# A change to a kernel

A Trainium2 kernel in raw Bass. Each change is traced through the code before it is run; then its result is given, and at the end why.

## The inputs

From the reference program:

~~~python
D_MODEL = 2048
BATCH = 1
SEQ = 256
DEPTH = 1
DEC_BATCH = 8
DEC_SEQ = 4
PAST_LEN = 2048
PAGE_SIZE = 128
D_MIX = D_MODEL
D_MLSTM = D_MIX // 2
N_HEADS = 4
HEAD_DIM = D_MLSTM // N_HEADS
D_CONV = D_MIX - D_MLSTM
CONV_WIDTH = 31
D_FF = 5632
CHUNK = 64
EPS = 1e-6
FFN_RES = 0.5
D_IN = 4 * D_MLSTM + 2 * D_CONV + 2 * N_HEADS
kernel_name = "hymba_mlstm_conformerconv_macaron_step"
_drawn_inputs = setup_inputs
def setup_inputs(seed: int = 0) -> dict:
    key = jax.random.key(seed)
    ks = iter(jax.random.split(key, 40))
    nrm = lambda shape, s: jax.random.normal(next(ks), shape, jnp.float32) * s
    gain = lambda shape: 1.0 + nrm(shape, 0.05)
    Lr = DEPTH
    b_f = jnp.broadcast_to(jnp.linspace(3.0, 6.0, N_HEADS, dtype=jnp.float32), (Lr, N_HEADS)) + nrm((Lr, N_HEADS), 0.01)
    return {
        "x_prompt": nrm((BATCH, SEQ, D_MODEL), 1.0),
        "x_sample": nrm((DEC_BATCH, DEC_SEQ, D_MODEL), 1.0),
        "state_mlstm_C": nrm((Lr, DEC_BATCH, N_HEADS, HEAD_DIM, HEAD_DIM), 0.1),
        "state_mlstm_n": nrm((Lr, DEC_BATCH, N_HEADS, HEAD_DIM), 0.1),
        "state_mlstm_m": nrm((Lr, DEC_BATCH, N_HEADS), 1.0),
        "state_conv": nrm((Lr, DEC_BATCH, CONV_WIDTH - 1, D_CONV), 0.5),
        "g_ffn1_pre": gain((Lr, D_MODEL)),
        "w_ffn1_gate": nrm((Lr, D_MODEL, D_FF), D_MODEL ** -0.5),
        "w_ffn1_up": nrm((Lr, D_MODEL, D_FF), D_MODEL ** -0.5),
        "w_ffn1_down": nrm((Lr, D_FF, D_MODEL), D_FF ** -0.5),
        "g_ffn1_post": gain((Lr, D_MODEL)),
        "g_mix_pre": gain((Lr, D_MODEL)),
        "w_in": nrm((Lr, D_MODEL, D_IN), D_MODEL ** -0.5),
        "b_igate": nrm((Lr, N_HEADS), 0.1),
        "b_fgate": b_f,
        "w_dw": nrm((Lr, CONV_WIDTH, D_CONV), CONV_WIDTH ** -0.5),
        "b_dw": nrm((Lr, D_CONV), 0.02),
        "g_conv_ln": gain((Lr, D_CONV)),
        "b_conv_ln": nrm((Lr, D_CONV), 0.02),
        "w_out": nrm((Lr, D_MIX, D_MODEL), D_MIX ** -0.5),
        "g_mix_post": gain((Lr, D_MODEL)),
        "g_ffn2_pre": gain((Lr, D_MODEL)),
        "w_ffn2_gate": nrm((Lr, D_MODEL, D_FF), D_MODEL ** -0.5),
        "w_ffn2_up": nrm((Lr, D_MODEL, D_FF), D_MODEL ** -0.5),
        "w_ffn2_down": nrm((Lr, D_FF, D_MODEL), D_FF ** -0.5),
        "g_ffn2_post": gain((Lr, D_MODEL)),
    }
def setup_inputs(seed=0):
    import zlib
    import numpy as np
    out = dict(_drawn_inputs(seed))
    spreads = {}
    factors = {'b_dw': 3.473, 'b_conv_ln': 7.614, 'g_ffn2_post': 3.455}
    for name, (base, spread) in spreads.items():
        noise = np.random.default_rng([zlib.crc32(name.encode()), seed]).standard_normal(out[name].shape)
        drawn = base * np.exp(spread * noise) if base else spread * noise
        out[name] = __import__('jax').numpy.asarray(drawn.astype(out[name].dtype))
    for name, factor in factors.items():
        out[name] = (out[name] * factor).astype(out[name].dtype)
    return out
~~~

## The kernel

This version passes the check below. Parts that the changes do not touch are left out, as marked.

~~~python
from contextlib import ExitStack
import concourse.bass as bass
import concourse.mybir as mybir
import numpy as np
F32 = mybir.dt.float32
F32R = mybir.dt.float32r
ALU = mybir.AluOpType
ACT = mybir.ActivationFunctionType
AX_X = mybir.AxisListType.X
P = 128
D_MODEL = 2048
D_FF = 5632
SEQ = 256
NB, NT = 8, 4
NS = NB * NT
TOK = SEQ + NS
H, DH = 4, 256
DC = DH // P
# ... lines 19 to 23 left out
XC = D_MODEL // P
CC = D_CONV // P
CH = 8
# ... lines 27 to 39 left out
LAST_BANK = 5
# ... lines 41 to 46 left out
EARLY_P, EARLY_T = FFN_PIECES, FFN_TILES
HEAD_P, HEAD_T = EARLY_P + XC // CH, EARLY_T + 1
OUT_P, OUT_T = EARLY_P + H * HEAD_TILES * XC // CH, EARLY_T + H * HEAD_TILES
# ... lines 50 to 57 left out
R_BM, R_EM, R_WI, R_GK, ROWS = 0, TOK, 2 * TOK, 2 * TOK + NS, 3 * TOK + NS
PADT = 1 + SEQ + NB * (1 + NT)
# ... lines 60 to 68 left out
GATE_M = 32
TAP_PAIRS = (4, 3, 3, 4)
TAPS_FROM = (13, 10, 10, 10)
LATE = (2, 0, 0, 3)
QUERY_AT = ((16, 4), (14, 1), (14, 1), (16, 1))
ATTEND_AT = ((17, 5), (15, 5), (15, 5), (17, 5))
# ... lines 75 to 80 stand in the diff
        for n, kind in enumerate(("a0", "b0", "a1", "b1")):
            if (h, kind) != EARLY:
# ... lines 83 to 105 left out
class Chain:
    def __init__(self, eng, sem):
        self.eng, self.sem, self.base, self.k, self.i, self.per = eng, sem, 0, 0, None, 0
    def link(self, ins):
        ins.then_inc(self.sem, 1)
        self.k += 1
        self.eng.wait_ge(self.sem, at(self.base + self.k, self.per, self.i))
    def enter(self, i, per):
        self.base, self.k, self.i, self.per = self.base + self.k, 0, i, per
    def leave(self, times):
        assert self.k == self.per, (self.k, self.per)
        self.base, self.k, self.i, self.per = self.base + self.per * times, 0, None, 0
def hybrid_layer_kernel(nc, stream, x_in, vecs, gate_w, gate_vec, c_in, n_in, conv_in,
                        y_out, cp_out, np_out, cs_out, ns_out, m_out, conv_out):
    with ExitStack() as ctx:
        def sb(name, shape, dt=F32):
            return ctx.enter_context(nc.sbuf_tensor(name, shape, dt))
        def sem(name):
            return ctx.enter_context(nc.semaphore(name))
# ... lines 125 to 131 left out
        ident = sb("ident", [P, P])
# ... lines 133 to 142 left out
        arena = [-(-nc.sbuf_base // 32) * 32]
        pad_bytes = -(-4 * PADT // 32) * 32
        def place(name, shape, dt=F32, where=None):
            t = nc.alloc_sbuf_tensor_at(name, shape, dt, offset=where if where is not None else arena[0])
            if where is None:
                arena[0] += -(-4 * int(np.prod(shape[1:])) // 32) * 32
            return t
        xl_at = arena[0]
        xl = place("xl", [P, XC, TOK], F32R)
        row_copy = nc.dram_tensor("row_copy", [H, ROWS], F32, kind="Internal").ap()
# ... lines 153 to 160 left out
        arena[0] = mix_at
        mh = place("mh", [P, D_MLSTM // P, TOK], F32R)
        ml = place("ml", [P, D_MLSTM // P, TOK], F32R)
        qkvo = place("qkvo", [P, 4, DC, TOK])
        yc = place("yc", [P, CC, TOK])
        c_at = arena[0]
        C = place("C", [P, NB, DC, DH])
        lfb = place("lfb", [H, PADT], F32, c_at)
        lfm = place("lfm", [H, PADT], F32, c_at + pad_bytes)
        igp = place("igp", [H, PADT], F32, c_at + 2 * pad_bytes)
# ... lines 171 to 173 left out
        bc = place("bc", [P, 2, ROWS])
        vtok = place("vtok", [P, 2, DH])
        k4 = place("k4", [P, DH], F32R)
        v4 = place("v4", [P, DH], F32R)
        vs = place("vs", [P, DH])
        wt = place("wt", [P, SEQ + P + NS])
        st = place("st", [P, SEQ + P + NS])
        col = place("col", [P, 6, H])
        qw = place("qw", [P, DC, 2, NS])
        assert arena[0] <= y_end, (arena, y_end)
        arena[0] = y_end
        gt = place("gt", [H, 5, TOK], F32, arena[0])
        vm_at = arena[0]
# ... lines 187 to 193 stand in the diff
        upad = place("upad", [P, 2, UP_W])
        prod_at = arena[0]
# ... lines 196 to 202 stand in the diff
        n0 = place("n0", [P, H, DC, NB])
        nns = place("nns", [P, H, DC, NB])
# ... lines 205 to 211 stand in the diff
        sel = place("sel", [P, NS + H])
        gv = place("gv", [H, 2 + NB])
        mout = place("mout", [H, 1 + NB])
# ... lines 215 to 221 stand in the diff
        bank = [psum[:, i, :] for i in range(8)]
# ... lines 223 to 246 left out
        dve_chain, pool_chain = sem("dve_chain"), sem("pool_chain")
        pads_ready, gf_ready, az_ready, e_ready, ln_ready = (sem("pads_ready"), sem("gf_ready"), sem("az_ready"),
                                                             sem("e_ready"), sem("ln_ready"))
        args_ready, rows_ready, m_ready = sem("args_ready"), sem("rows_ready"), sem("m_ready")
        rows_stored, bc_landed = sem("rows_stored"), [sem(f"bc_landed{n}") for n in range(2)]
# ... lines 252 to 256 left out
        tr_done, dec_hi, dec_lo, vm_ready, tr_evicted = (sem("tr_done"), sem("dec_hi"), sem("dec_lo"),
                                                         sem("vm_ready"), sem("tr_evicted"))
        kv4_ready = sem("kv4_ready")
        qw_ready, den_ready = sem("qw_ready"), sem("den_ready")
        qc_done, qc_evicted, cu_done, cu_evicted = (sem("qc_done"), sem("qc_evicted"), sem("cu_done"),
                                                    sem("cu_evicted"))
# ... lines 263 to 274 left out
        old_first, y_second, x_first, x_second = (sem("old_first"), sem("y_second"), sem("x_first"),
# ... lines 276 to 281 stand in the diff
        turned, late_turned = sem("turned"), sem("late_turned")
# ... lines 283 to 286 left out
        def padded(row, k):
            if k == 0:
                return row[:, 1:1 + SEQ]
            return row[:, 1 + SEQ:PADT].rearrange("h (b t) -> h b t", b=NB)[:, :, 1:1 + NT]
        def resets(row):
            return row[:, 1 + SEQ:PADT].rearrange("h (b t) -> h b t", b=NB)[:, :, 0:1]
        def compact(row, k):
# ... lines 294 to 301 stand in the diff
        def conv_b(h, j):
# ... lines 303 to 362 left out
        def _(pe):
# ... lines 364 to 530 left out
            def to_token_major(h):
# ... lines 532 to 535 left out
                for j, src in enumerate((2, 1)):
                    for c in range(DC):
                        mm = pe.transpose(bank[7][:, (2 * j + c) * P:(2 * j + c + 1) * P],
# ... lines 539 to 542 left out
                for t in range(2):
                    for c in range(DC):
                        mm = pe.transpose(bank[5][:, (2 * t + c) * P:(2 * t + c + 1) * P],
                                          qkvo[:, 2, c, t * P:(t + 1) * P], ident[:, :])
                mm.then_inc(tr_done, 1)
            def scores(h):
                pe.wait_ge(tile_evicted, tile_of(h, "q1") + 1)
                pe.wait_ge(dec_lo, h + 1)
# ... lines 551 to 555 left out
                for c in range(DC):
                    mm = pe.matmul(bank[7][:, SEQ + P:SEQ + P + NS], kv4[:, 0, c, :], q[:, c, SEQ:TOK],
                                   start=(c == 0), stop=(c == DC - 1))
                mm.then_inc(sc_done, 1)
            def query_memory(h):
# ... lines 561 to 564 left out
                    pe.wait_ge(ln_t, CC)
                for r in range(NB // Q_GROUP):
# ... lines 567 to 573 stand in the diff
            def denominators(h):
                pe.wait_ge(st_ready, h + 1)
                pe.wait_ge(sums_ready, h + 1)
                out = bank[7]
                pe.matmul(out[:, 0:P], ones[:, :], st[:, 0:P], start=True, stop=False, skip_group_check=True)
                pe.matmul(out[:, P:TOK], ones[:, :], scr[:, 4, P:TOK], start=False, stop=True, skip_group_check=True)\
                    .then_inc(num_done, 1)
            def attend(h):
                pe.wait_ge(tr_evicted, h + 1)
                pe.wait_ge(sums_ready, h + 1)
                pe.wait_ge(qc_evicted, h + 1)
                for e in range(DC):
                    out = bank[5 + e]
                    cols = slice(e * P, (e + 1) * P)
                    pe.matmul(out[:, 0:SEQ], vtok[:, 0, cols], st[:, 0:SEQ], start=True, stop=False,
                              skip_group_check=True)
                    pe.matmul(out[:, P:SEQ], vtok[:, 1, cols], st[:, SEQ:SEQ + P], start=False, stop=True,
# ... lines 591 to 607 stand in the diff
                else:
                    pe.wait_ge(late_turned, h)
                for t in range(2):
                    for c in range(DC):
                        mm = pe.transpose(bank[6][:, (2 * t + c) * P:(2 * t + c + 1) * P],
                                          late_kv[:, h, 2 + c, t * P:(t + 1) * P], ident[:, :])
                mm.then_inc(turned, 1)
            def prompt_memory(h):
# ... lines 616 to 621 left out
                for c in range(DC):
                    for t in range(2):
                        mm = pe.matmul(out[:, c * DH:(c + 1) * DH], late_kv[:, h, 2 + t, c * P:(c + 1) * P],
                                       late_kv[:, h, t, :], start=(t == 0), stop=(t == 1))
                mm.then_inc(late_done, 1)
            def ln_mean():
                pe.wait_ge(ysum_added, 2 * H)
                pe.matmul(bank[4][:, 0:TOK], ones[:, :], ysum[:, :], start=True, stop=True).then_inc(ln_sum, 1)
# ... lines 630 to 636 stand in the diff
                    if (h, k, j) == (0, 6, 2):
                        token_columns()
# ... lines 639 to 644 left out
                    if (k, j) == ((14, 5) if h else (15, 1)):
# ... lines 646 to 654 stand in the diff
                    gate_sums()
# ... lines 656 to 660 left out
            for p in range(MIX_FROM, MIX):
# ... lines 662 to 667 left out
                for j in range(CH):
                    k = p % 2 * CH + j
                    last = multiply(T, g, j, k, xh, xl, k == 0, k == XC - 1)
                    if j == CH - 1:
                        last.then_inc(piece_done, 1)
# ... lines 673 to 681 left out
            for n in range(4 * early):
# ... lines 683 to 689 left out
                last = multiply(OUT_T + q, OUT_P + p, j, k, mh, ml, k == 0, False)
# ... lines 691 to 738 left out
        def _(act):
# ... lines 740 to 854 left out
            def down_body(g, T, tiles, n, per, i, half, sq_from, d0, norm_at):
                t = 0
                for p in range(per):
                    split_hi(g + p + LOOK, per, i)
                    if (p + 1) * CH >= (t + 1) * n:
                        if half == 1:
# ... lines 861 to 865 left out
                            if c < XC - 1:
                                act.wait_ge(tile_evicted, T + t + 1)
                                src = y[:, c, :]
                            else:
                                act.wait_ge(piece_done, g + per)
                                src = bank[LAST_BANK][:, 0:TOK]
                            act.wait_ge(ssq_added, SQ_BUFS + sq_from + c - 1)
                            if c < XC - 1:
                                act.activation(sq[:, c % 2, :], src, ACT.Square).then_inc(sq_ready, 1)
# ... lines 875 to 879 left out
                            elif c == XC - 1:
                                act.activation(y[:, c, :], src, ACT.Copy).then_inc(tile_evicted, 1)
# ... lines 882 to 889 left out
            def gate_logs():
# ... lines 891 to 893 left out
                act.activation(g_e, g_az, ACT.Exp, scale=-1.0).then_inc(e_ready, 1)
                act.wait_ge(e_ready, 1)
                act.activation(bank[4][0:H, 0:TOK], g_e, ACT.Ln, bias=ones[0:H, 0:1]).then_inc(ln_ready, 1)
            def gate_rows():
                act.wait_ge(args_ready, 1)
                for k in range(2):
# ... lines 900 to 911 stand in the diff
                    act.activation(scr[:, 2:4, :], scr[:, 5:7, :], ACT.Sigmoid).then_inc(sigb_ready, 2)
# ... lines 913 to 924 left out
            def spread_rows(h):
                act.dma_start(bc[:, h % 2, :], row_copy[h:h + 1, :].broadcast_to([P, ROWS])).then_inc(bc_landed[h % 2], 16)
            def head_part(h, k):
                if k == 6 and h:
                    act.wait_ge(cs_stored, 16 * h)
                    act.dma_start(C[:, :, :, :], c_in[h]).then_inc(c_landed, 16)
                if h >= 2 and k == 0:
                    act.wait_ge(cu_evicted, NB * (h - 1))
# ... lines 933 to 939 stand in the diff
                    if h == 0:
# ... lines 941 to 945 left out
                    act.activation(wt[:, 0:SEQ], bc[:, h % 2, R_BM:R_BM + SEQ], ACT.Exp, bias=col[:, 0, h:h + 1])
                    act.activation(wt[:, SEQ:SEQ + P], bc[:, h % 2, R_BM + P:R_BM + SEQ], ACT.Exp, bias=col[:, 2, h:h + 1])
                    act.wait_ge(cap_added, h + 1)
                    act.activation(wt[:, SEQ + P:SEQ + P + NS], wt[:, SEQ + P:SEQ + P + NS], ACT.Exp,
                                   bias=col[:, 4, h:h + 1]).then_inc(w_exp, 1)
# ... lines 951 to 958 stand in the diff
                    if h:
                        act.wait_ge(cu_done, NB * h)
                    act.wait_ge(turn_ready, 2)
# ... lines 962 to 969 stand in the diff
                        act.wait_ge(late_stored, 32 * h)
                    act.activation(vtok[:, :, :].rearrange("p t e -> p (t e)"), bank[5][:, :], ACT.Copy)\
                       .then_inc(tr_evicted, 1)
                if k == 12:
                    act.wait_ge(tr_evicted, h + 1)
# ... lines 975 to 985 stand in the diff
                    act.dma_start(cs_out[h], C[:, :, :, :]).then_inc(cs_stored, 16)
            def gate_part(h, o):
                if o in (2, 4):
# ... lines 989 to 994 left out
                    act.activation(qkvo[:, 3, e, :], scr[:, 3, :], ACT.Sigmoid).then_inc(osig_ready, 1)
                if o in ((7, 7) if h == H - 1 else (5, 7)):
                    for e in (0, 1) if h == H - 1 else ((o - 5) // 2,):
                        act.wait_ge(hm_ready, 2 * h + e + 1)
                        act.activation(mh[:, h * DC + e, :], bank[5 + e][:, 0:TOK], ACT.Copy).then_inc(hm_hi, 1)
# ... lines 1000 to 1095 left out
        def _(dve):
# ... lines 1097 to 1244 left out
            def down_body(g, T, tiles, n, per, i, half, d0):
                t = 0
                for p in range(per):
                    split_lo(g + p + LOOK, per, i)
                    if (p + 1) * CH >= (t + 1) * n:
# ... lines 1250 to 1259 left out
                        else:
                            ins = dve.tensor_tensor(out, src, out, ALU.add)
                        ins.then_inc(tile_evicted, 1)
            def evict(p):
# ... lines 1264 to 1266 left out
                src = bank[tile_bank(T)][:, 0:TOK]
                dve.wait_ge(piece_done, HEAD_P + p)
                if kind[0] == "a":
                    if h:
                        dve.wait_ge(u_ready, 2 if (h, j) == (1, 1) else 2 * h + j)
                    ins = dve.tensor_tensor(conv_a(h, j), src, rstd[:, :], ALU.mult)
                elif kind[0] == "b":
                    if h:
                        dve.wait_ge(sigb_ready, 2 * h + j)
                    ins = dve.tensor_tensor(conv_b(h, j), src, rstd[:, :], ALU.mult)
                elif kind[0] == "k":
                    ins = dve.scalar_tensor_tensor(out=qkvo[:, 1, j, :], in0=src, scalar=DH ** -0.5, in1=rstd[:, :],
                                                   op0=ALU.mult, op1=ALU.mult)
                elif kind[0] == "v":
                    ins = dve.tensor_tensor(qkvo[:, 2, j, :], src, rstd[:, :], ALU.mult)
                elif kind[0] == "q":
                    ins = dve.tensor_tensor(qkvo[:, 0, j, :], src, rstd[:, :], ALU.mult)
                else:
                    if 2 * h + j:
                        dve.wait_ge(osig_ready, 2 * h + j)
                    ins = dve.tensor_tensor(scr[:, 3, :], src, rstd[:, :], ALU.mult)
# ... lines 1288 to 1297 left out
            dve.wait_ge(pads_ready, 2)
            dve.tensor_copy(resets(igp), m0)
            dve.wait_ge(consts_ready, 1)
            dve.wait_ge(sel_zero, 1)
            for n in range(2):
# ... lines 1303 to 1309 stand in the diff
            dve.wait_ge(piece_done, HEAD_P + MIX_FROM)
            gates, raw_f, raw_i = bank[7], bank[4][0:H, 0:TOK], bank[7][0:H, 0:TOK]
            log_f, b_run = bank[4][0:H, 0:TOK], bank[tile_bank(EARLY_T)][0:H, 0:PADT]
            bm_dec = bank[4][0:H, 0:NS].rearrange("h (b t) -> h b t", b=NB)
            dve.wait_ge(gates_done, 1)
            link(dve.tensor_tensor(raw_f, gates[NS:NS + H, 0:TOK], rstd[NS:NS + H, :], ALU.mult))
            dve.tensor_scalar(g_f, raw_f, gv[:, 1:2], None, ALU.add).then_inc(gf_ready, 1)
            link(dve.tensor_tensor(raw_i, raw_i, rstd[0:H, :], ALU.mult))
            for k in range(2):
                last = dve.tensor_scalar(padded(igp, k), compact(raw_i, k), gv[:, 0:1], None, ALU.add)
            last.then_inc(gates_read, 1)
# ... lines 1321 to 1325 left out
            for row in (lfm, lfb):
                for k in range(2):
                    last = dve.scalar_tensor_tensor(out=padded(row, k), in0=compact(g_f, k), scalar=0.0,
                                                    in1=compact(log_f, k), op0=ALU.min, op1=ALU.subtract)
            link(last)
            dve.wait_ge(tile_evicted, EARLY_T + 1)
            dve.tensor_tensor_scan(b_run, one[:, :], lfb[:, :], 0.0, ALU.mult, ALU.add)
            link(dve.tensor_tensor_scan(mrun[:, :], lfm[:, :], igp[:, :], 0.0, ALU.add, ALU.max))
            for k in range(2):
# ... lines 1335 to 1346 stand in the diff
            dve.tensor_copy(mout[:, 0:1], mrun[:, SEQ:SEQ + 1])
# ... lines 1348 to 1357 stand in the diff
                acc = bank[4][:, j * SEQ:(j + 1) * SEQ]
# ... lines 1359 to 1362 left out
                else:
                    dve.wait_ge(tap_chain, n - 1)
                    ins = dve.scalar_tensor_tensor(out=out, in0=up_prompt(j, SEQ, k), scalar=w, in1=acc,
                                                   op0=ALU.mult, op1=ALU.add)
                ins.then_inc(tap_chain, 1)
            def conv_decode(h):
                for j in range(2):
# ... lines 1370 to 1377 left out
                    dve.tensor_reduce(y_dec, prod[:, :, :, :], AX_X, ALU.add).then_inc(red_ready, 1)
# ... lines 1379 to 1384 left out
            def conv_part(h, c):
                if c == TAPS_FROM[h]:
                    dve.wait_ge(u_ready, 2 * h + 2)
                    dve.wait_ge(args_ready, 1)
                    if h:
                        dve.wait_ge(cu_evicted, NB * h)
                first = TAP_PAIRS[h] * (c - TAPS_FROM[h])
                if 0 <= first < TAPS:
                    for k in range(first, min(first + TAP_PAIRS[h], TAPS)):
# ... lines 1394 to 1397 left out
            def head_part(h, k):
                late = LATE[h] > 0
                if k == 7 and h == 0:
                    dve.wait_ge(colT_done, 1)
# ... lines 1402 to 1431 stand in the diff
                    dve.wait_ge(sc_done, h + 1)
# ... lines 1433 to 1436 left out
                    n = SEQ + P
                    dve.tensor_tensor(st[:, 0:n], bank[7][:, 0:n], wt[:, 0:n], ALU.mult)
# ... lines 1439 to 1446 stand in the diff
                       .then_inc(sums_ready, 1)
                if k == (16 if late else 15):
                    dve.wait_ge(qc_done, h + 1)
                    dve.wait_ge(turn_ready, 2)
                    dve.scalar_tensor_tensor(out=qct[:, :], in0=bank[4][:, 0:DH], scalar=turn[:, 0:1], in1=vs[:, :],
                                             op0=ALU.mult, op1=ALU.add).then_inc(qc_evicted, 1)
# ... lines 1453 to 1456 left out
                if k == 15:
                    dve.wait_ge(num_done, 3 * h + 1)
                    den = bank[7][:, 0:TOK]
                    link(dve.scalar_tensor_tensor(out=scr[:, 4, :], in0=den, scalar=-1.0,
                                                  in1=bc[:, h % 2, R_EM:R_EM + TOK], op0=ALU.mult, op1=ALU.max))
                    dve.tensor_tensor(scr[:, 4, :], den, scr[:, 4, :], ALU.max).then_inc(den_ready, 1)
# ... lines 1463 to 1471 stand in the diff
                                             op1=ALU.add).then_inc(cu_evicted, 1)
                if k == 22 and late:
                    new_normaliser(h)
            def new_normaliser(h):
                dve.wait_ge(kg_ready, h + 1)
                dve.tensor_reduce(nnp[:, h, :], scr[:, 5:7, 0:SEQ], AX_X, ALU.add)
                g_st = bc[:, h % 2, R_WI:R_GK].rearrange("p (b t) -> p b t", b=NB)[:, :, NT - 1:NT]
                for c in range(DC):
                    dve.tensor_tensor(ntmp[:, c, :], n0[:, h, c, :], g_st.rearrange("p b t -> p (b t)"), ALU.mult)
                link(dve.tensor_reduce(nred[:, :, :].rearrange("p c b -> p (c b)"),
                                       scr[:, 5:7, SEQ:TOK].rearrange("p c (b t) -> p c b t", b=NB), AX_X, ALU.add))
                dve.tensor_tensor(nns[:, h, :, :], ntmp[:, :, :], nred[:, :, :], ALU.add).then_inc(nn_ready, 1)
            def gate_part(h, o):
                late = h == H - 1
                if o in ((6,) if late else (4, 6)):
                    for e in (0, 1) if late else (o // 2 - 2,):
# ... lines 1488 to 1490 left out
                        dve.tensor_tensor(head, head, qkvo[:, 3, e, :], ALU.mult).then_inc(hm_ready, 1)
                if o in ((7,) if late else (6, 8)):
                    for e in (0, 1) if late else (o // 2 - 3,):
                        dve.wait_ge(hm_hi, 2 * h + e + 1)
                        dve.tensor_tensor(ml[:, h * DC + e, :], bank[5 + e][:, 0:TOK],
                                          mh[:, h * DC + e, :].bitcast(F32), ALU.subtract).then_inc(mix_ready, 1)
# ... lines 1497 to 1575 left out
        def _(pool):
# ... lines 1577 to 1642 left out
            pool.wait_ge(pool_chain, 1)
            pool.affine_select(out=ident[:, :], in_=ident[:, :], compare_op=ALU.not_equal, fill=1.0, base=0,
                               pattern=[[-1, P]], channel_multiplier=1).then_inc(consts_ready, 1)
# ... lines 1646 to 1655 left out
            pool.dma_start(n0[:, :, :, :], n_in).then_inc(small_landed, 16)
            pool.memset(lfb[:, :], 0.0)
            pool.memset(lfm[:, :], -3.0e38)
            pool.memset(igp[:, :], 0.0)
            pool.memset(mask4[:, :, :], 1.0)
            pool.memset(one[:, :], 1.0).then_inc(pads_ready, 1)
            pool.wait_ge(pads_ready, 1)
            pool.memset(resets(one), 0.0)
            pool.memset(one[:, 0:1], 0.0)
# ... lines 1665 to 1689 stand in the diff
                for j in ((0, 1) if c == 11 else ()) if h == 0 else {7 if h == 1 else 5: (0,), 9: (1,)}.get(c, ()):
# ... lines 1691 to 1695 left out
                    a, sig = qkvo[:, 3, 0, :] if (h, f"a{j}") == EARLY else conv_a(h, j), conv_sig(h, j)
# ... lines 1697 to 1705 left out
            def head_part(h, k):
                if k == 8:
# ... lines 1708 to 1717 left out
                    for c in range(DC):
                        last = pool.tensor_tensor(scr[:, 5 + c, :], qkvo[:, 1, c, :], bc[:, h % 2, R_GK:R_GK + TOK], ALU.mult)
                    last.then_inc(kg_ready, 1)
                if k == 10:
                    pool.wait_ge(w_exp, h + 1)
                    diag = wt[:, 0:2 * SEQ - P].rearrange("p (k l) -> p k l", l=P)[:, 0:3:2, :]
                    pool.affine_select(out=diag, in_=diag, compare_op=ALU.is_ge, fill=0.0, base=0,
                                       pattern=[[0, 2], [1, P]], channel_multiplier=-1).then_inc(w_ready, 1)
# ... lines 1726 to 1809 left out
    col = lambda v: v.reshape(-1, P).T
# ... lines 1811 to 1843 left out
~~~

## The check

Each version is built for the chip and then run in the instruction-level simulator with its race detector on. The run must end, and the outputs must be finite and agree with the reference within bounds. A version can fail by a data race, a semaphore race, a deadlock, NaN or inf, wrong values, a read of memory that it has not written, or a refusal by the build. The simulator fills memory that was never written with NaN and refuses most reads of bytes that still belong to an earlier tile.

## Change 1, to the kernel above

~~~diff
--- before.py
+++ after.py
@@ -75,6 +75,9 @@
 MIX_FROM = (FIRST - 1) * XC // CH
 DVE_LO = {h + k for h in KEYS_AT[1:3] for k in (12, 13, 14, 20, 21)} | {h + k for h in KEYS_AT[:1] for k in (18, 20)} | {MIX + k for k in (-9, -6, -5, -4, -1, 0, 1, 2, 4)}
 Q_GROUP = 4
+PAR = NB // Q_GROUP
+COPIES = P // NS
+UPDATE_ORDER = (0, 2, 1, 3, 4, 6, 5, 7)
 def tile_kinds():
     kinds = [None] * (H * HEAD_TILES - 1)
     for h in range(H):
@@ -187,7 +190,12 @@
         gwt_at = vm_at + 4 * 5 * TOK
         gwt = place("gwt", [P, XC, GATE_M], F32, gwt_at)
         assert gwt_at + 4 * XC * GATE_M <= vm_at + 4 * NB * DH
-        vm = place("vm", [P, NB, DH], F32R)
+        vm = place("vm", [P, PAR, DH], F32R, vm_at)
+        low_at = gwt_at + 4 * XC * GATE_M
+        low8 = place("low8", [P, P // 8], F32, low_at)
+        low16 = place("low16", [P, P // 16], F32, low_at + 4 * P // 8)
+        assert low_at + 4 * (P // 8 + P // 16) <= vm_at + 4 * NB * DH
+        arena[0] += 4 * NB * DH
         late_kv = place("late_kv", [P, H, 4, DH], F32, xl_at)
         late_c = place("late_c", [P, H, DC, DH], F32, vm_at)
         upad_at = arena[0]
@@ -196,7 +204,7 @@
         prod = place("prod", [P, NT, NB, TAPS])
         lnb = place("lnb", [P, 7, TOK], F32, upad_at)
         assert upad_at + 4 * 7 * TOK <= arena[0]
-        mask4 = place("mask4", [P, 4, NB], F32, prod_at)
+        mask4 = place("mask4", [P, Q_GROUP, PAR], F32, prod_at)
         rows = place("rows", [H, R_GK], F32, prod_at)
         both = place("both", [NS + H, SEQ + P], F32, prod_at + 4 * R_GK)
         assert prod_at + 4 * (R_GK + SEQ + P) <= arena[0]
@@ -205,7 +213,9 @@
         nnp = place("nnp", [P, H, DC])
         nred = place("nred", [P, DC, NB])
         ntmp = place("ntmp", [P, DC, NB])
-        mask = place("mask", [P, NB])
+        mask = place("mask", [P, PAR])
+        side = place("side", [P, 2, 2])
+        colv = place("colv", [P, 2, H])
         qwn = place("qwn", [P, DC, NS])
         cap = place("cap", [P, NS])
         turn = place("turn", [P, 2])
@@ -215,7 +225,7 @@
         assert arena[0] <= nc.sbuf_usable_end, (arena, nc.sbuf_usable_end)
         rowc, rowg = both[0:H, :], both[NS:NS + H, :]
         ysum = rpost
-        own = bass.AP(ident, 0, [[P, P], [Q_GROUP * NT, NB // Q_GROUP], [NS + NT, Q_GROUP], [1, NT]])
+        own = bass.AP(ident, 0, [[P, P], [NS + NT, Q_GROUP], [COPIES * NT, PAR], [1, NT]])
         qct = sq[:, :, :].rearrange("p a t -> p (a t)")[:, 0:DH]
         kv4 = cpr[:, :, :].rearrange("p c e -> p (c e)").rearrange("p (a c m) -> p a c m", a=2, c=DC)
         psum = ctx.enter_context(nc.psum_tensor("bank", [P, 8, 512], F32))
@@ -276,6 +286,7 @@
                                                   sem("x_second"))
         nn_ready = sem("nn_ready")
         cap_ready, cap_added = sem("cap_ready"), sem("cap_added")
+        low_ready, side_ready, colv_ready = sem("low_ready"), sem("side_ready"), sem("colv_ready")
         turn_ready, sums_ready = sem("turn_ready"), sem("sums_ready")
         late_stored, late_landed = sem("late_stored"), sem("late_landed")
         late_done, late_copied = sem("late_done"), sem("late_copied")
@@ -294,8 +305,10 @@
             if k == 0:
                 return row[:, 0:SEQ]
             return row[:, SEQ:TOK].rearrange("h (b t) -> h b t", b=NB)
-        def four(ap):
-            return ap.unsqueeze(2).broadcast_to([P, DC, P // NS, NS])
+        def copied(ap):
+            return ap.unsqueeze(2).broadcast_to([ap.shape[0], NB, COPIES, NT])
+        def in_copies(ap):
+            return ap.rearrange("p (b j t) -> p b j t", j=COPIES, t=NT)
         g_f, g_az, g_e, g_arg, g_wi = (gt[:, k, :] for k in range(5))
         def conv_a(h, j):
             return scr[:, j if h == 0 else 0, :]
@@ -567,7 +580,7 @@
                     for c in range(DC):
                         for j in range(Q_GROUP):
                             mm = pe.matmul(bank[4][NS * j:NS * (j + 1), 0:DH], qw[:, c, r, :],
-                                           C[:, r * Q_GROUP + j, c, :], start=(r + c == 0),
+                                           C[:, PAR * j + r, c, :], start=(r + c == 0),
                                            stop=(r == NB // Q_GROUP - 1 and c == DC - 1), skip_group_check=True,
                                            tile_position=(0, NS * j))
                 mm.then_inc(qc_done, 1)
@@ -591,17 +604,21 @@
                               skip_group_check=True)
                     pe.matmul(out[:, SEQ:TOK], qct[:, cols], st[:, SEQ + P:SEQ + P + NS], start=False, stop=True,
                               skip_group_check=True).then_inc(num_done, 1)
-            def update_memory(h, b):
-                if b < 2:
-                    pe.wait_ge(den_ready if b == 0 else qc_evicted, h + 1)
+            def update_memory(h, n):
+                if n:
+                    pe.wait_ge(cu_evicted, NB * h + 2 * n)
                 else:
-                    pe.wait_ge(cu_evicted, NB * h + b - 1)
-                pe.wait_ge(vm_ready, NB * h + b + 1)
-                out = bank[4 if b % 2 else 7]
+                    pe.wait_ge(den_ready, h + 1)
+                    pe.wait_ge(qc_evicted, h + 1)
+                    pe.wait_ge(vm_ready, PAR * (h + 1))
                 for c in range(DC):
-                    mm = pe.matmul(out[:, c * DH:(c + 1) * DH], k4[:, c * P:(c + 1) * P], vm[:, b, :],
-                                   start=True, stop=True)
-                mm.then_inc(cu_done, 1)
+                    for b in UPDATE_ORDER[2 * n:2 * n + 2]:
+                        g, r = divmod(b, PAR)
+                        own_rows = slice(NS * g, NS * (g + 1))
+                        mm = pe.matmul(bank[4 if g % 2 else 7][:, c * DH:(c + 1) * DH], k4[own_rows, c * P:(c + 1) * P],
+                                       vm[own_rows, r, :], start=True, stop=True, tile_position=(NS * g, 0))
+                        if c == DC - 1:
+                            mm.then_inc(cu_done, 1)
             def key_turns(h):
                 if h == 0:
                     pe.wait_ge(late_landed, 16)
@@ -630,7 +647,7 @@
             def ln_squares():
                 pe.wait_ge(ln_pair, 1)
                 pe.matmul(bank[4][:, 0:TOK], ones[:, :], lnb[:, 0, :], start=True, stop=True).then_inc(ln_sqsum, 1)
-            updates = {(16, 1): 0, (16, 4): 1, (16, 7): 2, (17, 2): 3, (17, 5): 4, (18, 0): 5, (18, 3): 6, (18, 6): 7}
+            updates = {(16, 1): 0, (16, 7): 1, (17, 5): 2, (18, 3): 3}
             def between(p, j):
                 for h in range(H):
                     k = p - KEYS_AT[h]
@@ -646,9 +663,9 @@
                         denominators(h)
                     if (k, j) == ATTEND_AT[h]:
                         attend(h)
-                    b = updates.get((k - LATE[h], j))
-                    if b is not None:
-                        update_memory(h, b)
+                    n = updates.get((k - LATE[h], j))
+                    if n is not None:
+                        update_memory(h, n)
                 if (p, j) == (MIX_FROM, 3):
                     pe.wait_ge(xsq_sum, 2)
                     feature_sums()
@@ -900,12 +917,14 @@
                     act.activation(compact(rows[:, R_EM:R_EM + TOK], k), padded(mrun, k), ACT.Exp, scale=-1.0)\
                        .then_inc(rows_ready, 1)
                 act.activation(rowg[:, 0:SEQ], rowc[:, 0:SEQ], ACT.Exp, bias=rows[:, SEQ - 1:SEQ]).then_inc(rows_ready, 1)
-                act.activation(rowg[:, SEQ:SEQ + P].rearrange("h (j i) -> h j i", i=NS),
-                               g_arg[:, 0:NS].unsqueeze(1).broadcast_to([H, P // NS, NS]), ACT.Exp).then_inc(rows_ready, 1)
+                act.activation(in_copies(rowg[:, SEQ:SEQ + P]),
+                               copied(g_arg[:, 0:NS].rearrange("h (b t) -> h b t", t=NT)), ACT.Exp).then_inc(rows_ready, 1)
                 act.activation(rows[:, R_WI:R_GK], g_wi[:, 0:NS], ACT.Exp).then_inc(rows_ready, 1)
                 act.wait_ge(rows_ready, 5)
                 act.dma_start(row_copy[:, 0:R_GK], rows[:, :]).then_inc(rows_stored, 16)
-                act.dma_start(row_copy[:, R_GK:ROWS], rowg[:, 0:TOK]).then_inc(rows_stored, 16)
+                act.dma_start(row_copy[:, R_GK:R_GK + SEQ], rowg[:, 0:SEQ]).then_inc(rows_stored, 16)
+                act.dma_start(row_copy[:, R_GK + SEQ:ROWS].rearrange("h (b t) -> h b t", t=NT),
+                              in_copies(rowg[:, SEQ:SEQ + P])[:, :, 0, :]).then_inc(rows_stored, 16)
             def conv_part(h, c):
                 if h == 0 and c == 9:
                     act.wait_ge(tile_evicted, tile_of(0, "b1") + 1)
@@ -933,7 +952,7 @@
                     act.wait_ge(nn_ready, h - 1)
                     spread_rows(h)
                 if h == 0 and k == 6:
-                    act.wait_ge(rows_stored, 32)
+                    act.wait_ge(rows_stored, 48)
                     spread_rows(0)
                     spread_rows(1)
                 if k == 9:
@@ -951,8 +970,9 @@
                 if k == 8:
                     act.wait_ge(tile_evicted, tile_of(h, "v1") + 1)
                     for n in range(2):
-                        last = act.activation(kv4[:, n, :, :].rearrange("p c (j t) -> p c j t", j=P // NS),
-                                              four(qkvo[:, 1 + n, :, SEQ:TOK]), ACT.Copy)
+                        for c in range(DC):
+                            last = act.activation(in_copies(kv4[:, n, c, :]), copied(
+                                qkvo[:, 1 + n, c, SEQ:TOK].rearrange("p (b t) -> p b t", t=NT)), ACT.Copy)
                     last.then_inc(kv4_ready, 1)
                 if k == 10:
                     act.wait_ge(tr_done, 2 * h + 1)
@@ -962,8 +982,9 @@
                     if h:
                         act.wait_ge(qc_evicted, h)
                     act.activation(vs[:, :], bank[7][:, 0:DH], ACT.Copy, scale=turn[:, 1:2])
-                    act.activation(v4[:, :], bank[7][:, 0:DH], ACT.Copy, scale=col[:, 5, h:h + 1])
-                    act.activation(k4[:, :], bank[7][:, DH:2 * DH], ACT.Copy).then_inc(dec_hi, 1)
+                    act.wait_ge(colv_ready, 1)
+                    act.activation(v4[:, :], bank[7][:, 0:DH], ACT.Copy, scale=colv[:, 1, h:h + 1])
+                    act.activation(k4[:, :], bank[7][:, DH:2 * DH], ACT.Copy, scale=side[:, 1, 0:1]).then_inc(dec_hi, 1)
                 if k == 11:
                     act.wait_ge(tr_done, 2 * h + 2)
                     if h:
@@ -975,11 +996,11 @@
                     act.dma_start(late[h][:, 0:2, :], vtok[:, :, :]).then_inc(late_stored, 16)
                     act.wait_ge(kg_ready, h + 1)
                     act.dma_start(late[h][:, 2:4, :], scr[:, 5:7, 0:SEQ]).then_inc(late_stored, 16)
-                if k in (12, 13):
+                if k == 12:
                     act.wait_ge(dec_lo, h + 1)
                     act.wait_ge(mask_ready, 1)
-                    for b in range(4 * (k - 12), 4 * (k - 11)):
-                        act.activation(vm[:, b, :], v4[:, :].bitcast(F32), ACT.Copy, scale=mask[:, b:b + 1])\
+                    for r in range(PAR):
+                        act.activation(vm[:, r, :], v4[:, :].bitcast(F32), ACT.Copy, scale=mask[:, r:r + 1])\
                            .then_inc(vm_ready, 1)
                 if k == 20 + LATE[h]:
                     act.wait_ge(cu_evicted, NB * (h + 1))
@@ -1303,7 +1324,7 @@
                 dve.tensor_reduce(sel[:, NS * n:NS * n + H],
                                   ident[:, :].rearrange("p (j m) -> p m j", m=GATE_M)[:, H * n:H * (n + 1), :], AX_X,
                                   ALU.add).then_inc(sel_ready, 1)
-            dve.tensor_reduce(mask[:, :], mask4[:, :, :].rearrange("p j b -> p b j"), AX_X, ALU.add)\
+            dve.tensor_reduce(mask[:, :], mask4[:, :, :].rearrange("p g r -> p r g"), AX_X, ALU.add)\
                .then_inc(mask_ready, 1)
             pre_factor(2)
             dve.wait_ge(rstd_ready, 2)
@@ -1335,12 +1356,10 @@
                 dve.tensor_tensor(compact(rows[:, R_BM:R_BM + TOK], k), padded(b_run, k), padded(mrun, k), ALU.subtract)
             dve.wait_ge(both_zero, 1)
             dve.tensor_tensor(rowc[:, 0:SEQ], padded(igp, 0), padded(b_run, 0), ALU.subtract)
-            four_dec = [H, P // NS, NB, NT]
-            dve.tensor_tensor(rowc[:, SEQ:SEQ + P].rearrange("h (j b t) -> h j b t", j=P // NS, t=NT),
-                              padded(igp, 1).unsqueeze(1).broadcast_to(four_dec),
-                              padded(b_run, 1).unsqueeze(1).broadcast_to(four_dec), ALU.subtract)
+            dve.tensor_tensor(in_copies(rowc[:, SEQ:SEQ + P]), copied(padded(igp, 1)), copied(padded(b_run, 1)),
+                              ALU.subtract)
             link(dve.tensor_tensor(bm_dec, padded(b_run, 1), padded(mrun, 1), ALU.subtract))
-            dve.tensor_tensor(g_arg[:, 0:NS].rearrange("h (b t) -> h b t", b=NB), compact(rowc, 1),
+            dve.tensor_tensor(g_arg[:, 0:NS].rearrange("h (b t) -> h b t", b=NB), in_copies(rowc[:, SEQ:SEQ + P])[:, :, 0, :],
                               bm_dec[:, :, NT - 1:NT].broadcast_to([H, NB, NT]), ALU.add)
             dve.tensor_tensor(g_wi[:, 0:NS].rearrange("h (b t) -> h b t", b=NB), bm_dec,
                               m0.broadcast_to([H, NB, NT]), ALU.add).then_inc(args_ready, 1)
@@ -1348,10 +1367,14 @@
             dve.tensor_copy(mout[:, 1:1 + NB].rearrange("h (b t) -> h b t", t=1),
                             padded(mrun, 1)[:, :, NT - 1:NT]).then_inc(m_ready, 1)
             dve.wait_ge(cap_ready, 1)
-            dve.tensor_reduce(ntmp[:, 0, :].rearrange("p (r j) -> p r j", j=Q_GROUP), own, AX_X, ALU.add)
+            dve.tensor_reduce(ntmp[:, 0, :].rearrange("p (g r) -> p g r", r=PAR), own, AX_X, ALU.add)
             link(dve.tensor_reduce(turn[:, 1:2], cap[:, :], AX_X, ALU.max))
             dve.tensor_reduce(turn[:, 0:1], ntmp[:, 0, :], AX_X, ALU.add).then_inc(turn_ready, 1)
             dve.tensor_scalar(turn[:, 1:2], turn[:, 1:2], 0.0, None, ALU.is_ge).then_inc(turn_ready, 1)
+            dve.wait_ge(low_ready, 2)
+            dve.tensor_reduce(side[:, 0, 0:1], low16[:, :], AX_X, ALU.add)
+            link(dve.tensor_reduce(side[:, 0, 1:2], low8[:, :], AX_X, ALU.add))
+            dve.tensor_scalar(side[:, 1, :], side[:, 0, :], -2.0, 1.0, ALU.mult, ALU.add).then_inc(side_ready, 1)
             def tap(h, j, k):
                 n = 2 * TAPS * h + 2 * k + j
                 w = vec[:, V_TAP + (2 * h + j) * TAPS + k:V_TAP + (2 * h + j) * TAPS + k + 1]
@@ -1402,30 +1425,36 @@
                     dve.tensor_copy(col[:, :, :].rearrange("p k h -> p (k h)"), bank[7][:, 0:6 * H])\
                        .then_inc(col_ready, 1)
                     dve.wait_ge(col_ready, 1)
+                    dve.wait_ge(side_ready, 1)
+                    for n in range(2):
+                        last = dve.tensor_scalar(colv[:, n, :], col[:, 5, :], side[:, n, 1:2], None, ALU.mult)
+                    last.then_inc(colv_ready, 1)
+                    dve.wait_ge(colv_ready, 1)
                 if k == 11:
                     dve.wait_ge(dec_hi, h + 1)
-                    for r in (NS, 3 * NS):
-                        dve.scalar_tensor_tensor(out=v4[r:r + NS, :], in0=bank[7][r:r + NS, 0:DH],
-                                                 scalar=col[r:r + NS, 5, h:h + 1], in1=v4[r:r + NS, :].bitcast(F32),
-                                                 op0=ALU.mult, op1=ALU.subtract)
-                    half = slice(2 * NS, P)
-                    dve.tensor_tensor(k4[half, :], bank[7][half, DH:2 * DH], k4[half, :].bitcast(F32), ALU.subtract)\
-                       .then_inc(dec_lo, 1)
+                    dve.scalar_tensor_tensor(out=v4[:, :], in0=bank[7][:, 0:DH], scalar=colv[:, 0, h:h + 1],
+                                             in1=v4[:, :].bitcast(F32), op0=ALU.mult, op1=ALU.add)
+                    dve.scalar_tensor_tensor(out=k4[:, :], in0=bank[7][:, DH:2 * DH], scalar=side[:, 0, 0:1],
+                                             in1=k4[:, :].bitcast(F32), op0=ALU.mult, op1=ALU.add).then_inc(dec_lo, 1)
                 if k == 12:
                     dve.wait_ge(tile_evicted, tile_of(h, "q1") + 1)
                     dve.wait_ge(bc_landed[h % 2], 16 * (h // 2 + 1))
                     if h:
                         dve.wait_ge(num_done, 3 * h)
-                    n, groups = Q_GROUP * NT, NB // Q_GROUP
-                    w = bc[:, h % 2, R_WI:R_GK].rearrange("p (r i) -> p r i", r=groups).unsqueeze(1)
-                    link(dve.tensor_tensor(bass.AP(qw, 0, [[DC * groups * NS, P], [groups * NS, DC], [NS + n, groups], [1, n]]),
-                                           qkvo[:, 0, :, SEQ:TOK].rearrange("p c (r i) -> p c r i", r=groups),
-                                           w.broadcast_to([P, DC, groups, n]), ALU.mult))
-                    for r in range(groups):
-                        old = n0[:, h, :, Q_GROUP * r:Q_GROUP * (r + 1)].unsqueeze(3).broadcast_to([P, DC, Q_GROUP, NT])
-                        last = dve.tensor_tensor(qwn[:, :, n * r:n * (r + 1)].rearrange("p c (b t) -> p c b t", t=NT),
-                                                 qw[:, :, r, n * r:n * (r + 1)].rearrange("p c (b t) -> p c b t", t=NT),
-                                                 old, ALU.mult)
+                    n = Q_GROUP * NT
+                    for r in range(PAR):
+                        w = bc[:, h % 2, R_WI:R_GK].rearrange("p (g r t) -> p r g t", r=PAR, t=NT)[:, r, :, :].unsqueeze(1)
+                        last = dve.tensor_tensor(
+                            qw[:, :, r, n * r:n * (r + 1)].rearrange("p c (g t) -> p c g t", t=NT),
+                            qkvo[:, 0, :, SEQ:TOK].rearrange("p c (g r t) -> p c r g t", r=PAR, t=NT)[:, :, r, :, :],
+                            w.broadcast_to([P, DC, Q_GROUP, NT]), ALU.mult)
+                    link(last)
+                    for r in range(PAR):
+                        old = n0[:, h, :, :].rearrange("p c (g r) -> p c r g", r=PAR)[:, :, r, :].unsqueeze(3)\
+                            .broadcast_to([P, DC, Q_GROUP, NT])
+                        last = dve.tensor_tensor(
+                            qwn[:, :, :].rearrange("p c (g r t) -> p c r g t", r=PAR, t=NT)[:, :, r, :, :],
+                            qw[:, :, r, n * r:n * (r + 1)].rearrange("p c (g t) -> p c g t", t=NT), old, ALU.mult)
                     link(last)
                     dve.tensor_tensor(qwn[:, 0, :], qwn[:, 0, :], qwn[:, 1, :], ALU.add).then_inc(qw_ready, 1)
                 if k == 13:
@@ -1439,8 +1468,8 @@
                     dve.wait_ge(tr_evicted, h + 1)
                     again = bank[5][:, 0:P + NS]
                     link(dve.tensor_tensor(again, bank[7][:, SEQ:n + NS], wt[:, SEQ:n + NS], ALU.mult))
-                    dve.tensor_tensor(st[:, n:n + NS].rearrange("p (r j t) -> p r j t", j=Q_GROUP, t=NT),
-                                      again[:, P:P + NS].rearrange("p (r j t) -> p r j t", j=Q_GROUP, t=NT),
+                    dve.tensor_tensor(st[:, n:n + NS].rearrange("p (g r t) -> p g r t", r=PAR, t=NT),
+                                      again[:, P:P + NS].rearrange("p (g r t) -> p g r t", r=PAR, t=NT),
                                       own, ALU.add).then_inc(st_ready, 1)
                     dve.tensor_tensor(scr[:, 4, P:SEQ], again[:, 0:P], st[:, P:SEQ], ALU.add)
                     dve.tensor_tensor(scr[:, 4, SEQ:TOK], again[:, P:P + NS], qwn[:, 0, :], ALU.add)\
@@ -1463,9 +1492,10 @@
                     dve.wait_ge(den_ready, h + 1)
                     dve.reciprocal(scr[:, 4, :], scr[:, 4, :]).then_inc(rden_ready, 1)
                 first = k - 16 - LATE[h]
-                for b in ((0, 1, 2), (3, 4), (5, 6, 7))[first] if 0 <= first < 3 else ():
-                    dve.wait_ge(cu_done, NB * h + b + 1)
-                    src = bank[4 if b % 2 else 7][:, :]
+                for n in ((0, 1), (2, 3), (4, 5, 6, 7))[first] if 0 <= first < 3 else ():
+                    dve.wait_ge(cu_done, NB * h + n + 1)
+                    b = UPDATE_ORDER[n]
+                    src = bank[4 if b // PAR % 2 else 7][:, :]
                     Cb = C[:, b, :, :].rearrange("p c e -> p (c e)")
                     g_st = bc[:, h % 2, R_WI + b * NT + NT - 1:R_WI + (b + 1) * NT]
                     dve.scalar_tensor_tensor(out=Cb, in0=Cb, scalar=g_st, in1=src, op0=ALU.mult,
@@ -1665,25 +1695,36 @@
             for j in range(2):
                 pool.memset(up_prompt(j, HIST), 0.0)
             pool.affine_select(out=mask4[:, :, :], in_=mask4[:, :, :], compare_op=ALU.is_ge, fill=0.0, base=0,
-                               pattern=[[-NS, 4], [-NT, NB]], channel_multiplier=1).then_inc(pool_chain, 1)
+                               pattern=[[-NS, Q_GROUP], [-COPIES * NT, PAR]], channel_multiplier=1).then_inc(pool_chain, 1)
             pool.wait_ge(pool_chain, 2)
-            pool.affine_select(out=mask4[:, :, :], in_=mask4[:, :, :], compare_op=ALU.is_ge, fill=0.0, base=NT - 1,
-                               pattern=[[NS, 4], [NT, NB]], channel_multiplier=-1).then_inc(pads_ready, 1)
+            pool.affine_select(out=mask4[:, :, :], in_=mask4[:, :, :], compare_op=ALU.is_ge, fill=0.0,
+                               base=COPIES * NT - 1, pattern=[[NS, Q_GROUP], [COPIES * NT, PAR]], channel_multiplier=-1)\
+                .then_inc(pads_ready, 1)
             pool.memset(both[:, :], 0.0).then_inc(both_zero, 1)
             pool.memset(ysum[:, :], 0.0)
-            turns = cap[:, :].rearrange("p (r j t) -> p r j t", j=Q_GROUP, t=NT)
+            turns = cap[:, :].rearrange("p (g r t) -> p r g t", r=PAR, t=NT)
             pool.memset(cap[:, :], 0.0).then_inc(pool_chain, 1)
             pool.wait_ge(pool_chain, 3)
             for n, (cm, step) in enumerate(((1, 0), (-1, 1))):
-                for r in range(NB // Q_GROUP):
-                    for lo, hi, at0 in ((0, 3, NS), (3, 4, 12 - (NS + NT) * 3)):
+                for r in range(PAR):
+                    for lo, hi, at0 in ((0, 3, NT), (3, 4, NS * 3 - (NS + NT) * 3)):
                         last = pool.affine_select(out=turns[:, r, lo:hi, :], in_=turns[:, r, lo:hi, :],
                                                   compare_op=ALU.is_ge, fill=-3.0e38,
-                                                  base=-cm * (at0 + Q_GROUP * NT * r + (NS + NT) * lo),
+                                                  base=-cm * (at0 + COPIES * NT * r + (NS + NT) * lo),
                                                   pattern=[[-cm * (NS + NT), hi - lo], [step, NT]], channel_multiplier=cm)
                 last.then_inc(cap_ready if n else pool_chain, 1)
                 if n == 0:
                     pool.wait_ge(pool_chain, 4)
+            for low, n in ((low8, 4), (low16, 8)):
+                pool.memset(low[:, :], 1.0).then_inc(pool_chain, 1)
+            pool.wait_ge(pool_chain, 6)
+            for low, n in ((low8, 4), (low16, 8)):
+                pool.affine_select(out=low[:, :], in_=low[:, :], compare_op=ALU.is_ge, fill=0.0, base=-n,
+                                   pattern=[[-2 * n, P // (2 * n)]], channel_multiplier=1).then_inc(pool_chain, 1)
+            pool.wait_ge(pool_chain, 8)
+            for low, n in ((low8, 4), (low16, 8)):
+                pool.affine_select(out=low[:, :], in_=low[:, :], compare_op=ALU.is_ge, fill=0.0, base=2 * n - 1,
+                                   pattern=[[2 * n, P // (2 * n)]], channel_multiplier=-1).then_inc(low_ready, 1)
             pool.wait_ge(xsq_sum, 2)
             split_lo(EARLY_P + 12)
             def conv_part(h, c):
~~~

### Trace

1. Hunks in order.
 - Constants: `PAR`=2, `COPIES`=4, `UPDATE_ORDER`.
 - Placement: `vm` is [P,2,DH] at `vm_at`; `low8` and `low16` are new; `arena[0]` is advanced by hand; `mask4` and `mask` shrink; `side` and `colv` are new; the strides of `own` change.
 - Semaphores `low_ready`, `side_ready`, `colv_ready`; helpers `copied` and `in_copies`.
 - PE: the `C` index in `query_memory`; `update_memory` becomes pairs of 32-row matmuls on banks 7 and 4; the `updates` table changes.
 - ACT: decode rows, three row DMAs with `rows_stored` 48, `kv4`, `v4`/`k4`, `vm`.
 - DVE: mask reduce, rows, `side`, `colv`, hi/lo split, `qw`/`qwn`, `st`, eviction order.
 - Pool: `mask4`, `cap`, `low8`/`low16`, `pool_chain` 5 to 8.

2. Placement. The region starting at `vm_at` holds 4*8*256 = 8192 bytes. `gt` takes 20*288 = 5760, `gwt` 2048 (to 7808), `low8` 64 and `low16` 32, ending at 7904. Both asserts hold. The arena moves by 8192 as before. `side` and `colv` add 32 bytes each, which is small. `vm` overlays `gt`, as it did before, and is written at k=12, after `rows_stored` has gated the row spread. `late_c` covers the low buffers, but the use of `low_ready` is finished in the gate section.

3. Pool masks. Is `mask` the right indicator? The first select needs p >= 32g+16r, the second p <= 32g+16r+15. Summed over g, `mask[:, r]` is 1 on the 16 rows of b=2g+r in each 32-row group. For `low8` (n=4) the rows satisfy 8i+4 <= p <= 8i+7, so the sum is bit 2 of p. For `low16` (n=8) the sum is bit 3. Chain: 4 after the first cap pass, two memsets give 6, two selects give 8, and each wait matches. `low_ready` reaches 2. Any later absolute use of `pool_chain` would be in lines left out.

4. Copy layout. `in_copies` puts (b,j,t) at 16b+4j+t = 32g+16r+4j+t, and 8*4*4 = 128. `kv4`, `rowc` and `rowg` all use it, so columns 4 and 5 of `col` agree with the score rows. `g_arg` reads copy 0 after `link` on the later `bm_dec` operation. The broadcasts have three free dimensions, as the removed `four_dec` ones had.

5. Row DMAs. `R_GK+SEQ:ROWS` has 32 elements, viewed as [H,8,4]; the source is copy 0, also [H,8,4]. Three DMAs give 48, which the changed wait asks for. `rows_ready` still collects five increments. Whether left-out code also waits on `rows_stored` is not printed.

6. Hi/lo split. With bit2 = 0, `colv[:,1]` is col and `colv[:,0]` is 0: v4 = hi + 0. With bit2 = 1, ACT writes -hi and DVE adds v*col, giving lo. `side` does the same for k with bit 3. The four copies therefore cover hi/lo of k times hi/lo of v. Who writes `side` before ACT reads it? DVE increments `side_ready`, waits for it, writes `colv` and increments `colv_ready` on the last write; ACT waits for `colv_ready` at k=10. The `side` reductions are linked before being read. DVE takes one PSUM input in each operation, which is legal. `dec_lo` on the last one covers both.

7. Query side. `qw` column 16r+4g+t holds the query of b=2g+r, and slot r contracts it with `C[PAR*j+r]`. The bank 4 row 32j+16r+4g+t is valid where g=j, which is 36g+16r+t. `own` names exactly 36g+16r+t in the order (g,r,t). The other columns of `qw` keep their earlier contents: the written places, r*NS+16r to +16, are those the old pattern wrote. `qwn` is stored in token order (g r t), matching `again`. Two links in k=12 remain two, so loop accounting is unchanged there.

8. Could a score copy fall on an `own` row? `cap` opens p from 36g+4+16r to that plus t for g=0..2, and from 96+16r for g=3. The chosen copy is (g+1) mod 4 while `own` uses copy g, so they are disjoint. The causal bound is start <= p <= start+t. `turn[:,1]` is 1 on those four rows of each sequence only, so `vs` and the query rows never overlap.

9. `update_memory`. The pairs are (0,2), (1,3), (4,6), (5,7), with g equal to (0,1), (0,1), (2,3), (2,3). Even g uses bank 7, odd g bank 4. The row tiles are (32g,0) with SBUF rows at 32g, a legal form by the Trainium skill (TensorE: Matmul & The Clock Gate). Could two row tiles write one bank together, a PSUM collision on the skill's PSUM page? Within a pair the banks differ; between pairs PE waits for `cu_evicted` >= 8h+2n, so both banks were read. At n=0, `den_ready` frees bank 7 and `qc_evicted` frees bank 4. Each c has its own 256 columns and nothing accumulates, so repeated `start=True` loses nothing. Contraction over 32 rows with the mask leaves 16 rows of b.

10. Counts and eviction. `cu_done` increments in PE order b0, b2, and matmuls complete in program order per the same TensorE page. DVE takes n=0 to b=0 from bank 7, n=1 to b=2 from bank 4, n=3 to b=3 from bank 4, n=7 to b=7 from bank 4, by `b // PAR % 2`. The total per head is still 8, so waits on NB*h keep their meaning. `vm_ready` gives 2 per head, against `PAR * (h + 1)`. `vm`, `v4` and `k4` are rewritten only after `cu_done` >= 8h.

11. Deadlock? PE at (17,5) now needs `cu_evicted` 8h+4, hence DVE's k=17 group, where the old (17,5) needed only 3. That group needs pair 1 from (16,7), already issued. `evict(p)` waits for `piece_done` HEAD_P+p, a count that does not include piece p itself (PE increments after its j=7), so DVE can reach k=17 without it. At (16,7) the k=16 group needs pair 0 from (16,1). At (18,3), 6 evictions are needed, two from k=18, both from pair 2, already issued. LATE shifts both sides equally. `colv_ready` depends only on early Pool work and `col`. No cycle appears in the printed lines.

12. Weighing. The layout, masks, split, counts and bank order agree. The riskiest access is the pair of row-tiled writes to banks 7 and 4, closed by `pe.wait_ge(cu_evicted, NB * h + 2 * n)` and the opposite bank for odd g. Remaining doubt lies in hidden uses of `rows_stored` or `pool_chain`. The forecast is a pass.

Verdict before the run: it passes the check (chance of passing: 80 in 100).

### Result

The version passed the check. It also gave the right result on a Trainium2 chip.

## Why change 1 passed

A near version failed with a data race:

~~~text
RaceCondition: Single-core race (core 0)
WRITE(rows_84) without proper synchronization with prior op WRITE(low8_82) which is Pool instruction #230, but this WRITE is only synchronized with Pool instructions through #214.
Prior Instruction I-13392 :  PL TensorScalarAffineSelect wait:S[pool_chain]>=8 out=[dt.float32@low8_82_set:[[16, 128], [1, 16]]] in=[R[Pool_zero], dt.float32@low8_82_set:[[16, 128], [1, 16]]] base=7 pattern=[[8, 16]] channel_multiplier=-1 compare_op=AluOpType.is_ge fill_value=nan  update:S[low_ready]++1
[cut]
~~~

From that version to this one:

~~~diff
--- before.py
+++ after.py
@@ -192,4 +192,8 @@
         assert gwt_at + 4 * XC * GATE_M <= vm_at + 4 * NB * DH
         vm = place("vm", [P, PAR, DH], F32R, vm_at)
+        low_at = gwt_at + 4 * XC * GATE_M
+        low8 = place("low8", [P, P // 8], F32, low_at)
+        low16 = place("low16", [P, P // 16], F32, low_at + 4 * P // 8)
+        assert low_at + 4 * (P // 8 + P // 16) <= vm_at + 4 * NB * DH
         arena[0] += 4 * NB * DH
         late_kv = place("late_kv", [P, H, 4, DH], F32, xl_at)
@@ -202,6 +206,4 @@
         assert upad_at + 4 * 7 * TOK <= arena[0]
         mask4 = place("mask4", [P, Q_GROUP, PAR], F32, prod_at)
-        low8 = place("low8", [P, P // 8], F32, prod_at + 64)
-        low16 = place("low16", [P, P // 16], F32, prod_at + 128)
         rows = place("rows", [H, R_GK], F32, prod_at)
         both = place("both", [NS + H, SEQ + P], F32, prod_at + 4 * R_GK)
~~~

The easiest thing to break was where `low8` and `low16` live. Pool builds them late, after `both_zero`, and DVE waits for them with `dve.wait_ge(low_ready, 2)` only after it has written `rows`.

In the near version they sat at `prod_at + 64` and `prod_at + 128`, so they held bytes 64 to 160 from `prod_at`. `rows` starts at `prod_at` and spans 4*608 = 2432 bytes on four partitions, so it covers both. The message names the `rows_84` write against Pool instruction #230, the `affine_select` with `base=7` that increments `low_ready`. The DVE write was ordered only through Pool #214, likely by an earlier wait in the gate section. A wait alone would not have made the overlay sound, because `rows` would overwrite `low8` on partitions 0 to 3 before the reduction reads it.

Here `low_at = gwt_at + 4 * XC * GATE_M` puts them at bytes 7808 to 7904 from `vm_at`. That is past `gt` (5760) and `gwt` (7808), and inside the 8192 bytes that the assert bounds. The smaller `vm` ends at 2048. `late_c` covers the bytes, but belongs to the late memory phase.

`mask4` still shares `prod_at` safely: DVE waits on `pads_ready` and reduces it before writing `rows`. The deciding rule, from the message, is that overlapping writes by two engines need a synchronising wait.

The trace in hindsight. The forecast was right. Step 2 decided it, by summing `gt`, `gwt`, `low8` and `low16` to 7904 of 8192 bytes and naming `late_c` as the later tenant. Step 3 closed the `pool_chain` counts up to 8, and step 9 the row-tile writes to banks 7 and 4. 

The trace did not contrast this placement with the `prod_at` bytes that `rows` reuses. Steps 3, 5 and 12 left open unseen uses of `pool_chain` and `rows_stored`; the pass settles them for the simulator, and the right result on the chip agrees. The writes of `late_c` are in left-out lines, so step 2's last point rested partly on them.

To carry over. When a change adds scratch that one engine fills late, list every buffer that overlays its bytes, and check that each other engine's write there is ordered with the fill and comes either before the fill, with that buffer's last read also before the fill, or after the last read of the scratch.
